# A change to a kernel

A Trainium2 kernel in raw Bass. Each change is traced through the code before it is run; then its result is given, and at the end why.

## The inputs

From the reference program:

~~~python
D_MODEL = 2048
BATCH = 1
SEQ = 256
DEPTH = 2
D_MIX = D_MODEL
GROUP_W = D_MIX // 4
EPS = 1e-6
ROPE_THETA = 10000.0
RET_HEADS = 4
RET_HD = GROUP_W // RET_HEADS
RET_CHUNK = 128
GLA_HEADS = 4
GLA_DK = GROUP_W // 2 // GLA_HEADS
GLA_DV = GROUP_W // GLA_HEADS
GLA_GATE_RANK = 16
GLA_TAU = 16.0
GLA_CHUNK = 64
POOL_GROUPS = 4
POOL_GW = GROUP_W // POOL_GROUPS
POOL_WINDOWS = (2, 4, 8, 16)
MLA_HEADS = 4
MLA_NOPE = 128
MLA_ROPE = 64
MLA_V = GROUP_W // MLA_HEADS
MLA_Q_RANK = D_MODEL // 4
MLA_KV_RANK = D_MODEL // 8
MLA_QBLOCK = 128
SPLIT_SIZES = (
    GROUP_W, GROUP_W, GROUP_W, GROUP_W,
    GLA_HEADS * GLA_DK, GLA_HEADS * GLA_DK, GROUP_W, GROUP_W,
    GLA_GATE_RANK, GLA_GATE_RANK,
    GROUP_W, GROUP_W,
    MLA_Q_RANK, MLA_KV_RANK, MLA_ROPE, GROUP_W,
)
IN_COLS = sum(SPLIT_SIZES)
kernel_name = "bidir_hybrid_headgroup_block"
_drawn_inputs = setup_inputs
def setup_inputs(seed: int = 0) -> dict:
    key = jax.random.key(seed)
    ks = jax.random.split(key, 20)
    f32 = jnp.float32
    def nrm(k, shape, scale):
        return jax.random.normal(k, shape, f32) * scale
    def gain(k, shape):
        return 1.0 + 0.02 * jax.random.normal(k, shape, f32)
    return {
        "x": jax.random.normal(ks[0], (BATCH, SEQ, D_MODEL), f32),
        "norm_g": gain(ks[1], (DEPTH, D_MODEL)),
        "w_in": nrm(ks[2], (DEPTH, D_MODEL, IN_COLS), D_MODEL ** -0.5),
        "ret_norm_g": gain(ks[3], (DEPTH, GROUP_W)),
        "gla_wa2_f": nrm(ks[4], (DEPTH, GLA_GATE_RANK, GLA_HEADS * GLA_DK), GLA_GATE_RANK ** -0.5),
        "gla_ba_f": nrm(ks[5], (DEPTH, GLA_HEADS * GLA_DK), 0.1),
        "gla_wa2_b": nrm(ks[6], (DEPTH, GLA_GATE_RANK, GLA_HEADS * GLA_DK), GLA_GATE_RANK ** -0.5),
        "gla_ba_b": nrm(ks[7], (DEPTH, GLA_HEADS * GLA_DK), 0.1),
        "gla_norm_g": gain(ks[8], (DEPTH, GROUP_W)),
        "pool_w": nrm(ks[9], (DEPTH, POOL_GROUPS, POOL_GW, POOL_GW), POOL_GW ** -0.5),
        "pool_scale": gain(ks[10], (DEPTH, GROUP_W)),
        "mla_q_norm_g": gain(ks[11], (DEPTH, MLA_Q_RANK)),
        "mla_wq_b": nrm(ks[12], (DEPTH, MLA_Q_RANK, MLA_HEADS * (MLA_NOPE + MLA_ROPE)), MLA_Q_RANK ** -0.5),
        "mla_kv_norm_g": gain(ks[13], (DEPTH, MLA_KV_RANK)),
        "mla_wkv_b": nrm(ks[14], (DEPTH, MLA_KV_RANK, MLA_HEADS * (MLA_NOPE + MLA_V)), MLA_KV_RANK ** -0.5),
        "mla_qk_norm_q": gain(ks[15], (DEPTH, MLA_NOPE + MLA_ROPE)),
        "mla_qk_norm_k": gain(ks[16], (DEPTH, MLA_NOPE + MLA_ROPE)),
        "w_out": nrm(ks[17], (DEPTH, D_MIX, D_MODEL), D_MIX ** -0.5),
    }
def setup_inputs(seed=0):
    import zlib
    import numpy as np
    out = dict(_drawn_inputs(seed))
    spreads = {}
    factors = {'ret_norm_g': 7.433,
     'gla_ba_f': 4.872,
     'gla_ba_b': 4.912,
     'gla_norm_g': 7.328,
     'pool_scale': 8.0,
     'mla_q_norm_g': 8.0,
     'mla_kv_norm_g': 8.0,
     'mla_qk_norm_q': 8.0,
     'mla_qk_norm_k': 8.0}
    for name, (base, spread) in spreads.items():
        noise = np.random.default_rng([zlib.crc32(name.encode()), seed]).standard_normal(out[name].shape)
        drawn = base * np.exp(spread * noise) if base else spread * noise
        out[name] = __import__('jax').numpy.asarray(drawn.astype(out[name].dtype))
    for name, factor in factors.items():
        out[name] = (out[name] * factor).astype(out[name].dtype)
    return out
~~~

## The kernel

This version passes the check below. Parts that the changes do not touch are left out, as marked.

~~~python
from contextlib import ExitStack
import concourse.bass as bass
from concourse import mybir
F32 = mybir.dt.float32
F32R = mybir.dt.float32r
I32 = mybir.dt.int32
ALU = mybir.AluOpType
ACT = mybir.ActivationFunctionType
AX_X = mybir.AxisListType.X
P = 128
D_MODEL, SEQ, DEPTH = 2048, 256, 2
MT = SEQ // P
KT = D_MODEL // P
GROUP_W = D_MODEL // 4
HEADS = 4
HD = GROUP_W // HEADS
GT = GROUP_W // P
EPS = 1e-6
GLA_DK, GLA_RANK, GLA_TAU, GLA_CHUNK = 64, 16, 16.0, 64
POOL_WINDOWS = (2, 4, 8, 16)
POOL_REACH = P + max(POOL_WINDOWS) // 2
NOPE, ROPE, Q_RANK, KV_RANK = 128, 64, 512, 256
QK_W = NOPE + ROPE
LAT_W = KV_RANK + 2 * GLA_RANK + ROPE
WA_ROW = 32
RING = 4
POOL_SPLITS = 3
GRAN = 2 * 512
SLOT = {"D": 0, "C": GT, "B": 2 * GT, "A": 3 * GT}
STAGES = {}
# ... lines 31 to 38 left out
ORDER = ([("mq", 8), ("lat", 8), ("mg", 8), ("pv", 2), ("wq0", 2), ("pv", 2), ("wq1", 2), ("pv", 2),
          ("wkv0", 2), ("pv", 1), ("wkv1", 2), ("pv", 1)]
         + [(n_, 8) for n_ in ("pg", "gqk", "gv", "gg", "rq", "rk", "rv", "rg", "out0", "out1", "out2", "out3")])
PAIR = {n_: i_ % 2 for i_, n_ in enumerate(
    ("mq", "lat", "mg", "pv", "pg", "gqk", "gv", "gg", "rq", "rk", "rv", "rg", "out0", "out1", "out2", "out3"))}
PAIR.update({n_: 0 for n_ in ("wq0", "wq1", "wkv0", "wkv1")})
PLAN, END, NTH = [], {}, {}
# ... lines 46 to 55 left out
PAIR_USES = tuple(used_)
GRANULES = len(PLAN)
PER_RING = GRANULES // RING
# ... lines 59 to 66 left out
CONST_W = nc_
G_NORM, G_Y, G_QN, G_KVN, G_QK = 0, KT, 2 * KT, 2 * KT + 4, 2 * KT + 6
GAIN_W = 2 * KT + 8
M_POOL, M_WA, M_ROPE = 0, GROUP_W, 2 * GROUP_W
MAT_W = 2 * GROUP_W + 2 * ROPE
class Signal:
    def __init__(self, sem, per_layer, primed):
        self.sem, self.per_layer, self.primed = sem, per_layer, primed
    def at(self, l, n):
        return self.sem, l * self.per_layer + (n + self.primed)
def build(nc, x_in, stream, mats_in, gains_in, consts_in, out):
    with ExitStack() as ctx:
        def sb(name, shape, dt=F32):
            return ctx.enter_context(nc.sbuf_tensor(name, shape, dt))
        def signal(name, per_layer, primed=0):
            return Signal(ctx.enter_context(nc.semaphore(name)), per_layer, primed)
# ... lines 83 to 87 left out
        yT_hi = sb("yT_hi", [P, KT, SEQ], F32R)
        yT_lo = sb("yT_lo", [P, KT, SEQ], F32R)
# ... lines 90 to 98 left out
        q_heads = sb("q_heads", [P, 2, 2, MT, 2, P])
# ... lines 100 to 103 left out
        def const(name):
            at, w = CONSTS[name]
            return consts[:, at:at + w]
        def area(at, width, pattern=None, **sizes):
            v = work[:, at:at + width]
            return v.rearrange(pattern, **sizes) if pattern else v
        zq = area(0, 1024, "p (m c) -> p m c", m=MT)
        zlat = area(1024, MT * LAT_W, "p (m c) -> p m c", m=MT)
        qr = area(1792, 512, "p (m h c) -> p m h c", m=MT, h=HEADS)
        q_sb = area(2304, 1536, "p (m h c) -> p m h c", m=MT, h=HEADS)
        probs = area(1792, 2048, "p (m h j) -> p m h j", m=MT, h=HEADS)
        kv_sb = area(3840, 2048, "p (m h c) -> p m h c", m=MT, h=HEADS)
        kr = area(5888, 512, "p (m h c) -> p m h c", m=MT, h=HEADS)
        sq_q = [area(0, 768), area(6400, 768)]
        sq_k = [area(0, 512), area(7936, 512)]
        rot_d = area(7424, 512, "p (m h c) -> p m h c", m=MT, h=HEADS)
        kpe = area(768, 128, "p (m c) -> p m c", m=MT)
        kpe_x = area(896, 128, "p (m c) -> p m c", m=MT)
        krT = area(0, 512, "p (a t) -> p a t", a=2)
        probsT = area(512, 1024, "p (b j t) -> p b j t", b=2, j=MT)
        u = area(6400, 1024, "p (m c) -> p m c", m=MT)
        pooledT = area(7424, 1024, "p (g t) -> p g t", g=4)
        zb = area(0, 1024, "p (m a c) -> p m a c", m=MT, a=2)
        v_b = area(1024, 1024, "p (m c) -> p m c", m=MT)
        la = area(2048, 1024, "p (m c) -> p m c", m=MT)
        score_b = area(2048, 1024, "p (m h i) -> p m h i", m=MT, h=HEADS)
        e_pos = area(3072, 1024, "p (d f t) -> p d f t", d=2, f=2)
        e_neg = area(4096, 1024, "p (d f t) -> p d f t", d=2, f=2)
        sq_b = area(4096, 512)
        e_rem = area(5120, 1024, "p (m d c) -> p m d c", m=MT, d=2)
        picked = area(7680, 512, "p (h i) -> p h i", h=HEADS)
# ... lines 135 to 145 left out
        def stats(n):
            at = [next(cols) for _ in range(n)][0]
            return stat[:, at:at + n]
        def stats_d(n):
            at = [next(cols_d) for _ in range(n)][0]
            return work[:, at:at + n]
# ... lines 152 to 161 left out
        pair = [[ctx.enter_context(nc.psum_tensor(f"pair{a}{m}", [P, 512], F32)) for m in range(MT)]
                for a in range(2)]
        bank = [ctx.enter_context(nc.psum_tensor(f"bank{b}", [P, 512], F32)) for b in range(4)]
# ... lines 165 to 175 left out
        cleared = signal("cleared", 0)
# ... lines 177 to 190 left out
        lk_filled, lkT_rounded, lkT_ready = signal("lk_filled", 1), signal("lkT_rounded", 2), signal("lkT_ready", 2)
        aT_filled, aT_ready = signal("aT_filled", 1), signal("aT_ready", 1)
        gate0_ready, gate1_ready = signal("gate0_ready", 2 * MT), signal("gate1_ready", 2 * MT)
        q_ready, kv_ready = signal("q_ready", 2 * MT), signal("kv_ready", 2 * MT)
        q_squared, q_ms_ready, q_rs_ready = signal("q_squared", MT), signal("q_ms_ready", 1), signal("q_rs_ready", 1)
        k_squared, k_ms_ready, k_rs_ready = signal("k_squared", MT), signal("k_ms_ready", 1), signal("k_rs_ready", 1)
        q_sq_read = signal("q_sq_read", 4)
        ob_sq_read, oa_sq_read = signal("ob_sq_read", 2), signal("oa_sq_read", 2)
        q_scaled, k_scaled = signal("q_scaled", MT), signal("k_scaled", 1)
        q_turned, k_turned = signal("q_turned", 1), signal("k_turned", 1)
        tq_filled, qT_rounded, qT_ready = signal("tq_filled", 2), signal("qT_rounded", 2), signal("qT_ready", 2)
        tk_filled, kT_rounded, kT_ready = signal("tk_filled", 2), signal("kT_rounded", 2), signal("kT_ready", 2)
        tr_filled, qr_ready, krT_ready = signal("tr_filled", 2), signal("qr_ready", 2), signal("krT_ready", 1)
        sd_filled, top_ready, probs_ready = signal("sd_filled", 4), signal("top_ready", 4), signal("probs_ready", 8)
        inv_ready = signal("inv_ready", 1)
        pt_filled, probsT_ready, pv_done = signal("pt_filled", 4), signal("probsT_ready", 4), signal("pv_done", 4)
        yD_ready, yD_filled = signal("yD_ready", 8), signal("yD_filled", 2)
        yTD_rounded, yTD_ready = signal("yTD_rounded", 4), signal("yTD_ready", 4)
        u_ready, cp_filled, pooled_ready = signal("u_ready", MT), signal("cp_filled", 2), signal("pooled_ready", 2)
        cm_filled, yC_ready, yC_filled = signal("cm_filled", 2, primed=1), signal("yC_ready", 2), signal("yC_filled", 2)
        yTC_rounded, yTC_ready = signal("yTC_rounded", 4), signal("yTC_ready", 4)
        zb_ready, v_b_ready = signal("zb_ready", MT), signal("v_b_ready", MT)
        la_filled, soft_ready, la_ready = signal("la_filled", 2), signal("soft_ready", 2), signal("la_ready", 2, primed=1)
        cum_filled, e_ready = signal("cum_filled", 2), signal("e_ready", 4)
        rem_filled, e_rem_ready = signal("rem_filled", 2), signal("e_rem_ready", 2)
# ... lines 216 to 225 left out
        aq_filled, qT_a_ready = signal("aq_filled", 2), signal("qT_a_ready", 2)
        ak_filled, kT_a_ready = signal("ak_filled", 2), signal("kT_a_ready", 2)
        sa_filled, score_a_ready = signal("sa_filled", 4), signal("score_a_ready", 4)
        oa_filled, oa_squared, oa_ms_ready, oa_rs_ready = (
            signal("oa_filled", 2), signal("oa_squared", 2), signal("oa_ms_ready", 1), signal("oa_rs_ready", 1))
        yA_ready, yA_filled = signal("yA_ready", 8, primed=1), signal("yA_filled", 2)
        yTA_rounded, yTA_ready = signal("yTA_rounded", 4, primed=1), signal("yTA_ready", 4, primed=1)
        def bcast(ap, axis, n):
            shape = list(ap.shape)
            assert shape[axis] == 1
            shape[axis] = n
            return ap.broadcast_to(shape)
        def per_head(s):
            return s.rearrange("p (m h o) -> p m h o", m=MT, o=1)
        block = ctx.enter_context(nc.Block())
        @block.sync
        def _(sp):
            sp.dma_start(x[:, :, 0:512], x_in.rearrange("(m p) (c n) -> c p m n", p=P, c=4)[0]
                         ).then_inc(x_loaded[0].sem, 16)
            with sp.Fori(0, DEPTH) as l:
                with sp.Fori(0, PER_RING) as k:
                    for r in range(RING):
                        sp.wait_ge(*split[r].at(l, k))
                        sp.dma_start(raw[r][:], stream[l, k, r]).then_inc(loaded[r].sem, 16)
            for c in range(4):
# ... lines 251 to 256 left out
        def _(pe):
# ... lines 258 to 261 left out
            with pe.Fori(0, DEPTH) as l:
                pos = [0]
                def granules(upto):
                    for j in range(pos[0], upto):
                        name, slots = PLAN[j]
                        width, src, base, n_slots, per = STAGES[name]
                        a, r = PAIR[name], j % RING
                        first = slots[0] == base
                        if first:
                            pe.wait_ge(*taken[a].at(l, MT * NTH[name]))
                        if name == "wq0" and first:
                            pe.wait_ge(*lqT_ready.at(l, 4))
                        if name == "wkv0" and first:
                            pe.wait_ge(*lkT_ready.at(l, 2))
                        if name == "out0" and slots[0] % GT == 0:
                            pe.wait_ge(*(yTD_ready, yTC_ready, yTB_ready, yTA_ready)[slots[0] // GT].at(l, 4))
                        t_hi, t_lo = (xT_hi, xT_lo) if src == "x" else (yT_hi, yT_lo)
                        def product(i, m, x_part, w_part, last=False):
                            return nc.tensor.matmul(
                                pair[a][m][:, 0:width], x_part[:, slots[i], m * P:(m + 1) * P],
                                w_part[r][:, i * 512:i * 512 + width],
                                start=(slots[i] == base and x_part is t_hi and w_part is hi), stop=last)
                        each = [(i, m) for i in range(per) for m in range(MT)]
                        if name == "mq":
                            pe.wait_ge(*rounded[r].at(l, j // RING + 1))
                            pe.wait_ge(*xT_rounded.at(l, slots[-1] + 1))
                            for i, m in each:
                                product(i, m, t_hi, hi)
                            pe.wait_ge(*xT_ready.at(l, slots[-1] + 1))
                        pe.wait_ge(*split[r].at(l, j // RING + 1))
                        ends = slots[-1] == base + n_slots - 1
                        if name.startswith("out") and ends:
                            each.sort(key=lambda im: im[1])
                        for i, m in each:
                            if name != "mq":
                                product(i, m, t_hi, hi)
                            product(i, m, t_hi, lo)
                            mm = product(i, m, t_lo, hi, last=ends and i == per - 1)
                            if name.startswith("out") and ends and (i, m) == (per - 1, 0):
                                mm.then_inc(half_out.sem, 1)
                        mm.then_inc(multiplied[r].sem, 1)
                    assert pos[0] <= upto
                    pos[0] = upto
                def turn(b, tiles):
                    for i, tile in enumerate(tiles):
                        t = nc.tensor.transpose(bank[b][:, i * P:(i + 1) * P], tile, ident)
                    return t
                def turn_x(f):
                    turn(f % 4, [x[:, m, kt * P:(kt + 1) * P] for kt in (2 * f, 2 * f + 1)
                                 for m in range(MT)]).then_inc(x_filled.sem, 1)
# ... lines 312 to 346 left out
                turn(0, [qr[:, m, 2 * a:2 * a + 2, :].rearrange("p h c -> p (h c)") for a in range(2)
                         for m in range(MT)]).then_inc(tr_filled.sem, 1)
                granules(46)
                for f in range(2):
# ... lines 351 to 354 left out
                granules(47)
                pe.wait_ge(*k_turned.at(l, 1))
                pe.wait_ge(*qT_ready.at(l, 2))
                turn(1, [kr[:, m, 2 * a:2 * a + 2, :].rearrange("p h c -> p (h c)") for a in range(2)
                         for m in range(MT)]).then_inc(tr_filled.sem, 1)
                granules(49)
                def scores_d(m):
                    for f in range(2):
                        b = (2 + 2 * m + f) % 4
                        if m == 0:
                            pe.wait_ge(*kT_ready.at(l, f + 1))
                        else:
                            pe.wait_ge(*(qr_ready, krT_ready)[f].at(l, (2, 1)[f]))
                        if m == 0 and f == 0:
                            pe.wait_ge(*qT_ready.at(l, 2))
                            pe.wait_ge(*kT_ready.at(l, 2))
                            pe.wait_ge(*qr_ready.at(l, 2))
                            pe.wait_ge(*krT_ready.at(l, 1))
                        for i, h in enumerate((2 * f, 2 * f + 1)):
                            acc = bank[b][:, i * SEQ:(i + 1) * SEQ]
                            q_hi = yT_hi[:, SLOT["B"] + h, m * P:(m + 1) * P]
                            q_lo = yT_lo[:, SLOT["B"] + h, m * P:(m + 1) * P]
                            k_hi, k_lo = yT_hi[:, SLOT["A"] + h, :], yT_lo[:, SLOT["A"] + h, :]
                            nc.tensor.matmul(acc, q_hi, k_hi, start=True, stop=False)
                            nc.tensor.matmul(acc, q_hi, k_lo, start=False, stop=False)
                            nc.tensor.matmul(acc, q_lo, k_hi, start=False, stop=False)
                            mm = nc.tensor.matmul(acc, q_heads[:, 0, f, m, i, :], krT[:, f, :],
                                                  start=False, stop=True)
                        mm.then_inc(sd_filled.sem, 1)
                scores_d(0)
                granules(50)
                scores_d(1)
                granules(54)
                def turn_probs(h):
                    b = 2 + h % 2
                    if h < 2:
                        pe.wait_ge(*probs_ready.at(l, 8))
                    else:
                        pe.wait_ge(*probsT_ready.at(l, h - 1))
                    turn(b, [probs[:, m, h, j * P:(j + 1) * P] for j in range(MT)
                             for m in range(MT)]).then_inc(pt_filled.sem, 1)
                def times_v(h):
                    pe.wait_ge(*probsT_ready.at(l, h + 1))
                    for m in range(MT):
                        for j in range(MT):
                            mm = nc.tensor.matmul(bank[m][:, h * HD:(h + 1) * HD],
                                                  probsT[:, h % 2, j, m * P:(m + 1) * P],
                                                  kv_sb[:, j, h, NOPE:NOPE + HD],
                                                  start=(h == 0 and j == 0), stop=(h == 3 and j == 1),
                                                  skip_group_check=True)
                    mm.then_inc(pv_done.sem, 1)
                turn_probs(0)
                turn_probs(1)
# ... lines 408 to 416 left out
                def turn_y(b0, y, filled):
                    for f in range(2):
                        turn(b0 + f, [y[:, m, kt * P:(kt + 1) * P] for kt in (2 * f, 2 * f + 1)
                                      for m in range(MT)]).then_inc(filled.sem, 1)
# ... lines 421 to 426 left out
                for f in range(2):
                    for i, g in enumerate((2 * f, 2 * f + 1)):
# ... lines 429 to 431 left out
                        mm = nc.tensor.matmul(acc[:, SEQ - POOL_REACH:SEQ], u[:, 1, g * P:(g + 1) * P],
                                              band[:, g, 1, :], start=False, stop=True,
                                              skip_group_check=True)
                    mm.then_inc(cp_filled.sem, 1)
                granules(63)
                pe.wait_ge(*pooled_ready.at(l, 2))
                pe.wait_ge(*yTD_ready.at(l, 4))
                pe.wait_ge(*mats_loaded.at(l, 16))
                for m in range(MT):
                    for g in range(4):
                        mm = nc.tensor.matmul(bank[2 + m][:, g * P:(g + 1) * P],
                                              pooledT[:, g, m * P:(m + 1) * P],
                                              mats[:, M_POOL + g * P:M_POOL + (g + 1) * P],
                                              start=True, stop=True)
                    mm.then_inc(cm_filled.sem, 1)
                granules(65)
                pe.wait_ge(*yC_ready.at(l, 2))
                turn_y(0, gate1, yC_filled)
                pe.wait_ge(*aT_ready.at(l, 1))
                for m in range(MT):
                    nc.tensor.matmul(bank[2 + m][:], aT[:, m, :], mats[:, M_WA:M_WA + GROUP_W],
                                     start=True, stop=True).then_inc(la_filled.sem, 1)
                granules(72)
                pe.wait_ge(*la_ready.at(l, 2))
                pe.wait_ge(*yTC_ready.at(l, 4))
                for d, tri in enumerate(("tri_f", "tri_b")):
                    for f in range(2):
                        for m in range(MT):
                            at = d * 2 * P + f * P
                            mm = nc.tensor.matmul(bank[d][:, f * SEQ + m * P:f * SEQ + (m + 1) * P],
                                                  la[:, m, at:at + P], const(tri), start=True, stop=True)
                    mm.then_inc(cum_filled.sem, 1)
                for m in range(MT):
                    nc.tensor.matmul(bank[2 + m][:, 0:2 * P], const("after"), la[:, m, 0:2 * P],
                                     start=True, stop=True)
                    nc.tensor.matmul(bank[2 + m][:, 2 * P:4 * P], const("before"), la[:, m, 2 * P:4 * P],
                                     start=True, stop=True).then_inc(rem_filled.sem, 1)
                granules(75)
                pe.wait_ge(*zb_ready.at(l, MT))
# ... lines 471 to 475 left out
                def scores_b(m):
                    for d in range(2):
                        if m == 0:
                            pe.wait_ge(*e_rem_ready.at(l, d + 1))
                        for f in range(2):
                            mm = nc.tensor.matmul(
                                bank[(2 + 2 * m + d) % 4][:, f * SEQ:(f + 1) * SEQ],
                                e_neg[:, d, f, m * P:(m + 1) * P],
                                q_heads[:, d, f, m].rearrange("p i t -> p (i t)"), start=True, stop=True)
                        mm.then_inc(sb_filled.sem, 1)
                pe.wait_ge(*q_b_ready.at(l, 4))
                pe.wait_ge(*k_b_ready.at(l, 2))
# ... lines 488 to 490 left out
                def outer_kv(m):
                    pe.wait_ge(*k_dec_ready.at(l, 2 * m + 2))
                    pe.wait_ge(*picked_ready.at(l, 2 * m + 2))
                    for d in range(2):
                        for h in range(HEADS):
                            mm = nc.tensor.matmul(bank[(2 + 2 * m + d) % 4][:, h * HD:(h + 1) * HD],
                                                  k_dec[:, d, h], v_b[:, m, h * HD:(h + 1) * HD],
                                                  start=True, stop=True)
                        mm.then_inc(kv_filled.sem, 1)
                pe.wait_ge(*v_b_ready.at(l, MT))
                outer_kv(0)
# ... lines 502 to 540 left out
                for h in range(HEADS):
# ... lines 542 to 548 left out
                    for j in range(MT):
                        mm = nc.tensor.matmul(bank[h][:, j * SEQ:(j + 1) * SEQ],
                                              kT_a[:, h, j * P:(j + 1) * P], qT_a[:, h, :],
                                              start=True, stop=True)
                    mm.then_inc(sa_filled.sem, 1)
                granules(102)
                pe.wait_ge(*v_a_ready.at(l, MT))
                pe.wait_ge(*score_a_ready.at(l, 4))
                for m in range(MT):
                    for h in range(HEADS):
                        for j in range(MT):
                            mm = nc.tensor.matmul(bank[m][:, h * HD:(h + 1) * HD],
# ... lines 561 to 563 left out
                                                  skip_group_check=True)
                    mm.then_inc(oa_filled.sem, 1)
                granules(109)
                pe.wait_ge(*yA_ready.at(l, 8))
# ... lines 568 to 570 left out
        def _(act):
# ... lines 572 to 577 left out
            with act.Fori(0, DEPTH) as l:
                pos, step = [0], [0]
                def splits(upto):
                    for j in range(pos[0], upto):
                        r = j % RING
                        act.wait_ge(*loaded[r].at(l, 16 * (j // RING + 1)))
                        act.wait_ge(*multiplied[r].at(l, j // RING))
                        per, width = len(PLAN[j][1]), STAGES[PLAN[j][0]][0]
                        cut = [t[r][:].rearrange("p (i n) -> p i n", i=2)[:, 0:per, 0:width] for t in (hi, raw)]
                        nc.scalar.activation(cut[0], cut[1], ACT.Copy).then_inc(rounded[r].sem, 1)
                    assert pos[0] <= upto
                    pos[0] = upto
                def chained(ins):
                    step[0] += 1
                    ins.then_inc(act_step.sem, 1)
                    act.wait_ge(*act_step.at(l, step[0]))
                def stage_done(name):
                    act.wait_ge(*multiplied[(END[name] - 1) % RING].at(l, (END[name] - 1) // RING + 1))
                def take(name, dst, rs, ready, func=ACT.Copy, cols=512):
                    stage_done(name)
                    a = PAIR[name]
                    for m in range(MT):
                        nc.scalar.activation(dst(m), pair[a][m][:, 0:cols], func,
                                             scale=rs[:, m:m + 1]).then_inc(ready.sem, 1)
                    act.wait_ge(*ready.at(l, take_n[name]))
                    for m in range(MT):
                        act.sem_inc(taken[a].sem, 1)
                take_n = {"mq": 2, "lat": 2, "mg": 2, "wq0": 2, "wq1": 4, "wkv0": 2, "wkv1": 4, "pv": 2,
                          "pg": 2, "gqk": 2, "gv": 2, "gg": 4, "rq": 2, "rk": 2, "rv": 2, "rg": 4}
                def round_tiles(f0, filled, rounded_, dst, b0, gain, n_banks=2, slot0=0):
                    for f in range(n_banks):
                        act.wait_ge(*filled.at(l, f0 + f + 1))
                        for i in range(2):
                            kt = 2 * f + i
                            nc.scalar.activation(dst[:, slot0 + kt, :], bank[(b0 + f) % 4][:, i * SEQ:(i + 1) * SEQ],
                                                 ACT.Copy, scale=gains[:, gain + kt:gain + kt + 1]
                                                 ).then_inc(rounded_.sem, 1)
                def square_x(c):
                    act.wait_ge(x_loaded[c].sem, 16)
                    act.wait_ge(*added[c].at(l, 0))
                    if c > 0:
                        act.wait_ge(*x_squared.at(l, 2 * c))
                    for m in range(MT):
                        nc.scalar.activation(gate0[:, m, :], x[:, m, c * 512:(c + 1) * 512], ACT.Square,
                                             accum_out=x_sq[:, m, c:c + 1]).then_inc(x_squared.sem, 1)
                act.wait_ge(cleared.sem, 1)
                nc.scalar.activation(table_loader[:, 0:1], minus_half[:, 0:1], ACT.Copy)
                splits(1)
# ... lines 626 to 654 left out
                act.wait_ge(*aT_filled.at(l, 1))
                act.wait_ge(cleared.sem, 5)
                nc.scalar.activation(aT[32:64, :, :], bank[3][32:64, 0:MT * P].rearrange("p (m t) -> p m t", m=MT),
                                     ACT.Copy).then_inc(aT_ready.sem, 1)
                splits(26)
                act.wait_ge(*lk_squared.at(l, 2 * MT))
# ... lines 661 to 678 left out
                    act.wait_ge(*q_sq_read.at(l, 2))
                    nc.scalar.activation(sq_k[m].rearrange("p (h c) -> p h c", h=HEADS),
                                         kv_sb[:, m, :, 0:NOPE], ACT.Square).then_inc(k_squared.sem, 1)
                take("pv", lambda m: u[:, m, :], x_rs, u_ready)
                splits(43)
                for f in range(2):
                    act.wait_ge(*tq_filled.at(l, f + 1))
                    nc.scalar.activation(yT_hi[:, SLOT["B"] + 2 * f:SLOT["B"] + 2 * f + 2, :].rearrange("p h t -> p (h t)"),
                                         bank[f][:], ACT.Copy, scale=gains[:, G_QK:G_QK + 1]
                                         ).then_inc(qT_rounded.sem, 1)
                splits(46)
                act.wait_ge(*tr_filled.at(l, 1))
                act.wait_ge(cleared.sem, 5)
                for i in range(2):
                    nc.scalar.activation(q_heads[64 * i:64 * i + 64, 0, :, :, i, :],
                                         bank[0][64 * i:64 * i + 64, :].rearrange("p (a m t) -> p a m t", a=2, m=MT),
                                         ACT.Copy).then_inc(qr_ready.sem, 1)
                splits(48)
                for f in range(2):
                    act.wait_ge(*tk_filled.at(l, f + 1))
                    nc.scalar.activation(yT_hi[:, SLOT["A"] + 2 * f:SLOT["A"] + 2 * f + 2, :].rearrange("p h t -> p (h t)"),
                                         bank[2 + f][:], ACT.Copy, scale=gains[:, G_QK + 1:G_QK + 2]
                                         ).then_inc(kT_rounded.sem, 1)
                splits(49)
                act.wait_ge(*tr_filled.at(l, 2))
                nc.scalar.activation(krT[:].rearrange("p a t -> p (a t)"), bank[1][:], ACT.Copy
                                     ).then_inc(krT_ready.sem, 1)
                for m in range(MT):
                    splits(52 + m)
                    for f in range(2):
                        n = 2 * m + f
                        act.wait_ge(*top_ready.at(l, n + 1))
                        for i in range(2):
                            h = 2 * f + i
                            at = m * HEADS + h
                            nc.scalar.activation(probs[:, m, h, :], bank[(2 + n) % 4][:, i * SEQ:(i + 1) * SEQ],
                                                 ACT.Exp, bias=neg_top[:, at:at + 1], scale=QK_W ** -0.5,
                                                 accum_out=p_sum[:, at:at + 1]).then_inc(probs_ready.sem, 1)
                splits(54)
# ... lines 718 to 722 left out
                round_tiles(0, yD_filled, yTD_rounded, yT_hi, 2, G_Y + SLOT["D"], slot0=SLOT["D"])
                for f in range(2):
                    act.wait_ge(*cp_filled.at(l, f + 1))
                    nc.scalar.activation(pooledT[:, 2 * f:2 * f + 2, :].rearrange("p g t -> p (g t)"), bank[f][:],
                                         ACT.Copy).then_inc(pooled_ready.sem, 1)
                splits(67)
                round_tiles(0, yC_filled, yTC_rounded, yT_hi, 0, G_Y + SLOT["C"], slot0=SLOT["C"])
# ... lines 730 to 786 left out
                for f in range(2):
                    act.wait_ge(*aq_filled.at(l, f + 1))
                    nc.scalar.activation(qT_a[:, 2 * f:2 * f + 2, :].rearrange("p h t -> p (h t)"), bank[f][:],
                                         ACT.Copy).then_inc(qT_a_ready.sem, 1)
                splits(97)
                for f in range(2):
                    act.wait_ge(*ak_filled.at(l, f + 1))
                    nc.scalar.activation(kT_a[:, 2 * f:2 * f + 2, :].rearrange("p h t -> p (h t)"), bank[2 + f][:],
                                         ACT.Copy).then_inc(kT_a_ready.sem, 1)
                splits(98)
                take("rv", lambda m: v_a[:, m, :], x_rs, v_a_ready)
# ... lines 798 to 810 left out
        def _(dve):
# ... lines 812 to 815 left out
            with dve.Fori(0, DEPTH) as l:
                pos, step = [POOL_SPLITS], [0]
                def splits(upto):
                    for j in range(pos[0], upto):
                        r = j % RING
                        dve.wait_ge(*rounded[r].at(l, j // RING + 1))
                        per, width = len(PLAN[j][1]), STAGES[PLAN[j][0]][0]
                        cut = [t[r][:].rearrange("p (i n) -> p i n", i=2)[:, 0:per, 0:width] for t in (lo, raw, hi)]
                        nc.vector.tensor_tensor(cut[0], cut[1], cut[2].bitcast(F32), ALU.subtract
                                                ).then_inc(split[r].sem, 1)
                    assert pos[0] <= upto
                    pos[0] = upto
                def chained(ins):
                    step[0] += 1
                    ins.then_inc(dve_step.sem, 1)
                    dve.wait_ge(*dve_step.at(l, step[0]))
                def lo_tiles(rounded_, ready, dst_hi, dst_lo, b0, gain, n_banks=2, slot0=0, r0=0):
                    for f in range(n_banks):
                        dve.wait_ge(*rounded_.at(l, r0 + 2 * f + 2))
                        for i in range(2):
                            kt = 2 * f + i
                            nc.vector.scalar_tensor_tensor(
                                out=dst_lo[:, slot0 + kt, :], in0=bank[(b0 + f) % 4][:, i * SEQ:(i + 1) * SEQ],
                                scalar=gains[:, gain + kt:gain + kt + 1], in1=dst_hi[:, slot0 + kt, :].bitcast(F32),
                                op0=ALU.mult, op1=ALU.subtract).then_inc(ready.sem, 1)
                def mean_square(sq, ms, width, ready):
                    nc.vector.tensor_scalar(ms, sq, 1.0 / width, EPS, ALU.mult, ALU.add).then_inc(ready.sem, 1)
# ... lines 843 to 883 left out
                def table(which, part, n):
                    return bcast(rope_tab[:, which, part].rearrange("p m (o c) -> p m o c", o=1), 2, n)
# ... lines 886 to 904 left out
                def lo_pair(rounded_, ready, b0, slot0, gain):
                    for f in range(2):
                        dve.wait_ge(*rounded_.at(l, f + 1))
                        at = slice(slot0 + 2 * f, slot0 + 2 * f + 2)
                        nc.vector.scalar_tensor_tensor(
                            out=yT_lo[:, at, :].rearrange("p h t -> p (h t)"), in0=bank[b0 + f][:],
                            scalar=gains[:, gain:gain + 1],
                            in1=yT_hi[:, at, :].rearrange("p h t -> p (h t)").bitcast(F32),
                            op0=ALU.mult, op1=ALU.subtract).then_inc(ready.sem, 1)
                lo_pair(qT_rounded, qT_ready, 0, SLOT["B"], G_QK)
                splits(45)
                dve.wait_ge(*k_rs_ready.at(l, 1))
                nc.vector.tensor_tensor(kv_sb[:, :, :, 0:NOPE], kv_sb[:, :, :, 0:NOPE], bcast(per_head(k_rs), 3, NOPE),
                                        ALU.mult).then_inc(k_scaled.sem, 1)
                splits(46)
                zpe = zlat[:, :, LAT_W - ROPE:LAT_W]
                chained(nc.vector.tensor_tensor(kpe[:], zpe, rope_tab[:, 1, 0], ALU.mult))
                for a in range(2):
                    chained(nc.vector.tensor_tensor(kpe_x[:, :, a * half:(a + 1) * half],
                                                    zpe[:, :, (1 - a) * half:(2 - a) * half],
                                                    rope_tab[:, 1, 1, :, a * half:(a + 1) * half], ALU.mult))
                chained(nc.vector.tensor_tensor(kpe[:], kpe[:], kpe_x[:], ALU.add))
                nc.vector.tensor_tensor(kr[:], bcast(kpe[:].rearrange("p m (o c) -> p m o c", o=1), 2, HEADS),
                                        bcast(per_head(k_rs), 3, ROPE), ALU.mult).then_inc(k_turned.sem, 1)
                splits(48)
                lo_pair(kT_rounded, kT_ready, 2, SLOT["A"], G_QK + 1)
                for m in range(MT):
                    splits(52 + m)
                    for f in range(2):
                        n = 2 * m + f
                        dve.wait_ge(*sd_filled.at(l, n + 1))
                        at = slice(2 * n, 2 * n + 2)
                        chained(nc.vector.tensor_reduce(top[:, at], bank[(2 + n) % 4][:].rearrange("p (h j) -> p h j", h=2),
                                                        AX_X, ALU.max))
                        nc.vector.tensor_scalar(neg_top[:, at], top[:, at], -QK_W ** -0.5, None, ALU.mult
                                                ).then_inc(top_ready.sem, 1)
                splits(55)
                dve.wait_ge(*probs_ready.at(l, 8))
                nc.vector.reciprocal(p_inv, p_sum).then_inc(inv_ready.sem, 1)
                def keep_probsT(h):
                    dve.wait_ge(*pt_filled.at(l, h + 1))
                    if h >= 2:
                        dve.wait_ge(*pv_done.at(l, h - 1))
                    nc.vector.tensor_copy(probsT[:, h % 2].rearrange("p j t -> p (j t)"), bank[2 + h % 2][:]
                                          ).then_inc(probsT_ready.sem, 1)
# ... lines 950 to 958 left out
                def gated(b, y, m, scales, ready):
                    for h in range(HEADS):
                        at = slice(h * HD, (h + 1) * HD)
                        nc.vector.scalar_tensor_tensor(
                            out=y[:, m, at], in0=bank[b][:, at], scalar=scales[:, m * HEADS + h:m * HEADS + h + 1],
                            in1=y[:, m, at], op0=ALU.mult, op1=ALU.mult).then_inc(ready.sem, 1)
# ... lines 965 to 967 left out
                lo_tiles(yTD_rounded, yTD_ready, yT_hi, yT_lo, 2, G_Y + SLOT["D"], slot0=SLOT["D"])
# ... lines 969 to 975 left out
                lo_tiles(yTC_rounded, yTC_ready, yT_hi, yT_lo, 0, G_Y + SLOT["C"], slot0=SLOT["C"])
                splits(70)
                for m in range(MT):
                    dve.wait_ge(*soft_ready.at(l, m + 1))
                    nc.vector.scalar_tensor_tensor(out=la[:, m, :], in0=bank[2 + m][:], scalar=0.0, in1=la[:, m, :],
                                                   op0=ALU.min, op1=ALU.subtract).then_inc(la_ready.sem, 1)
                splits(76)
                dve.wait_ge(*tb_filled.at(l, 1))
# ... lines 984 to 1000 left out
                def decay_k(m):
                    for c in range(2):
                        rows = slice(64 * c, 64 * c + 64)
                        nc.vector.tensor_tensor(
                            k_dec[rows, :, :, 64 * c:64 * c + 64],
                            bcast(zb[rows, m, 1:2, :].rearrange("p o (h k) -> p o h k", h=HEADS), 1, 2),
                            e_rem[rows, m].rearrange("p d (h k) -> p d h k", h=HEADS), ALU.mult
                            ).then_inc(k_dec_ready.sem, 1)
                splits(78)
                dve.wait_ge(*e_rem_ready.at(l, 2))
                dve.wait_ge(cleared.sem, 5)
                decay_k(0)
                dve.wait_ge(*bits_ready.at(l, 2))
                def pick(m):
                    for d, dst in enumerate((score_b[:, m], picked)):
                        dve.wait_ge(*sb_filled.at(l, 2 * m + d + 1))
                        if m == 1 and d == 1:
                            dve.wait_ge(*score_b_ready.at(l, 1))
                        nc.vector.tensor_tensor(
                            dst.bitcast(I32), bank[(2 + 2 * m + d) % 4][:].rearrange("p (h i) -> p h i", h=HEADS).bitcast(I32),
                            bcast(keep_bits[:, d:d + 1, :], 1, HEADS), ALU.bitwise_and).then_inc(picked_ready.sem, 1)
                    dve.wait_ge(*picked_ready.at(l, 2 * m + 2))
                    nc.vector.tensor_tensor(score_b[:, m], score_b[:, m], picked[:], ALU.add
                                            ).then_inc(score_b_ready.sem, 1)
# ... lines 1025 to 1043 left out
                def head_squares(sq, m, squared, read):
                    dve.wait_ge(*squared.at(l, m + 1))
                    nc.vector.tensor_reduce(o_sq[:, m * HEADS:(m + 1) * HEADS], sq.rearrange("p (h c) -> p h c", h=HEADS),
                                            AX_X, ALU.add).then_inc(read.sem, 1)
# ... lines 1048 to 1058 left out
                    def tab(name, n):
                        return bcast(const(name).rearrange("p (m o c) -> p m o c", m=MT, o=1), 2, n)
# ... lines 1061 to 1134 left out
                def rsqrt(ms, rs, ms_ready, rs_ready):
                    pool.wait_ge(*ms_ready.at(l, 1))
                    n = ms.shape[1]
                    pool.tensor_tensor(rs, ms, minus_half[:, 0:n], ALU.pow).then_inc(rs_ready.sem, 1)
# ... lines 1139 to 1167 left out
    def put(name, value):
        at, w = CONSTS[name]
        c[:, at:at + w] = np.asarray(value, np.float64).reshape(P, w)
    i = np.arange(P)
    k, t = i[:, None], i[None, :]
    same = (k // GLA_CHUNK) == (t // GLA_CHUNK)
# ... lines 1174 to 1186 left out
    def angles(dim):
        inv = (1.0 / (np.float32(10000.0) ** (np.arange(0, dim, 2, dtype=np.float32) / np.float32(dim)))).astype(np.float32)
        a = (np.arange(SEQ, dtype=np.float32)[:, None] * inv[None, :]).astype(np.float64)
        return a.reshape(MT, P, dim // 2).transpose(1, 0, 2)
# ... lines 1191 to 1210 left out
    at = dict(zip(names, np.cumsum((0,) + widths[:-1])))
# ... lines 1212 to 1216 left out
        for name, (width, src, base, n_slots, per) in STAGES.items():
# ... lines 1218 to 1229 left out
    def columns(v):
        return v.reshape(-1, P).T
# ... lines 1232 to 1249 left out
def kernel(**inputs):
    import numpy as np
    import concourse.bacc as bacc
    from concourse.bass_utils import run_bass_kernel_spmd
    arrays = lay_out({n: np.asarray(v) for n, v in inputs.items()})
    arrays = {n: np.ascontiguousarray(v) for n, v in arrays.items()}
    nc = bacc.Bacc("TRN2", target_bir_lowering=False, num_devices=1)
    args = [nc.dram_tensor(n, v.shape, F32, kind="ExternalInput").ap() for n, v in arrays.items()]
    out = nc.dram_tensor("out", (SEQ, D_MODEL), F32, kind="ExternalOutput").ap()
    build(nc, *args, out)
    result = run_bass_kernel_spmd(nc, [arrays], core_ids=[0])
    return result.results[0]["out"].reshape(1, SEQ, D_MODEL)
~~~

## The check

Each version is built for the chip and then run in the instruction-level simulator with its race detector on. The run must end, and the outputs must be finite and agree with the reference within bounds. A version can fail by a data race, a semaphore race, a deadlock, NaN or inf, wrong values, a read of memory that it has not written, or a refusal by the build. The simulator fills memory that was never written with NaN and refuses most reads of bytes that still belong to an earlier tile.

## Change 1, to the kernel above

~~~diff
--- before.py
+++ after.py
@@ -119,7 +119,6 @@
         rot_d = area(7424, 512, "p (m h c) -> p m h c", m=MT, h=HEADS)
         kpe = area(768, 128, "p (m c) -> p m c", m=MT)
         kpe_x = area(896, 128, "p (m c) -> p m c", m=MT)
-        krT = area(0, 512, "p (a t) -> p a t", a=2)
         probsT = area(512, 1024, "p (b j t) -> p b j t", b=2, j=MT)
         u = area(6400, 1024, "p (m c) -> p m c", m=MT)
         pooledT = area(7424, 1024, "p (g t) -> p g t", g=4)
@@ -200,7 +199,8 @@
         q_turned, k_turned = signal("q_turned", 1), signal("k_turned", 1)
         tq_filled, qT_rounded, qT_ready = signal("tq_filled", 2), signal("qT_rounded", 2), signal("qT_ready", 2)
         tk_filled, kT_rounded, kT_ready = signal("tk_filled", 2), signal("kT_rounded", 2), signal("kT_ready", 2)
-        tr_filled, qr_ready, krT_ready = signal("tr_filled", 2), signal("qr_ready", 2), signal("krT_ready", 1)
+        tr_filled, qr_rounded, kr_rounded = signal("tr_filled", 2), signal("qr_rounded", 2), signal("kr_rounded", 4)
+        qr_ready, kr_ready = signal("qr_ready", 2), signal("kr_ready", 2)
         sd_filled, top_ready, probs_ready = signal("sd_filled", 4), signal("top_ready", 4), signal("probs_ready", 8)
         inv_ready = signal("inv_ready", 1)
         pt_filled, probsT_ready, pv_done = signal("pt_filled", 4), signal("probsT_ready", 4), signal("pv_done", 4)
@@ -235,6 +235,10 @@
             assert shape[axis] == 1
             shape[axis] = n
             return ap.broadcast_to(shape)
+        def rotary(slot, i, half):
+            return yT_hi[64 * half:64 * half + 64, slot + i:slot + 4:2, :]
+        def bank_rows(b, i):
+            return bank[b][64 * i:64 * i + 64, :].rearrange("p (f t) -> p f t", f=2)
         def per_head(s):
             return s.rearrange("p (m h o) -> p m h o", m=MT, o=1)
         block = ctx.enter_context(nc.Block())
@@ -364,12 +368,12 @@
                         if m == 0:
                             pe.wait_ge(*kT_ready.at(l, f + 1))
                         else:
-                            pe.wait_ge(*(qr_ready, krT_ready)[f].at(l, (2, 1)[f]))
+                            pe.wait_ge(*(qr_ready, kr_ready)[f].at(l, 2))
                         if m == 0 and f == 0:
                             pe.wait_ge(*qT_ready.at(l, 2))
                             pe.wait_ge(*kT_ready.at(l, 2))
                             pe.wait_ge(*qr_ready.at(l, 2))
-                            pe.wait_ge(*krT_ready.at(l, 1))
+                            pe.wait_ge(*kr_ready.at(l, 2))
                         for i, h in enumerate((2 * f, 2 * f + 1)):
                             acc = bank[b][:, i * SEQ:(i + 1) * SEQ]
                             q_hi = yT_hi[:, SLOT["B"] + h, m * P:(m + 1) * P]
@@ -378,8 +382,11 @@
                             nc.tensor.matmul(acc, q_hi, k_hi, start=True, stop=False)
                             nc.tensor.matmul(acc, q_hi, k_lo, start=False, stop=False)
                             nc.tensor.matmul(acc, q_lo, k_hi, start=False, stop=False)
-                            mm = nc.tensor.matmul(acc, q_heads[:, 0, f, m, i, :], krT[:, f, :],
-                                                  start=False, stop=True)
+                            nc.tensor.matmul(acc, yT_hi[:, SLOT["D"] + h, m * P:(m + 1) * P],
+                                             yT_hi[:, SLOT["C"] + h, :], start=False, stop=False)
+                            rows = slice(64 * i, 64 * i + 64)
+                            mm = nc.tensor.matmul(acc, yT_hi[rows, SLOT["D"] + h, m * P:(m + 1) * P],
+                                                  yT_lo[rows, SLOT["D"] + f, :], start=False, stop=True)
                         mm.then_inc(sd_filled.sem, 1)
                 scores_d(0)
                 granules(50)
@@ -688,11 +695,8 @@
                                          ).then_inc(qT_rounded.sem, 1)
                 splits(46)
                 act.wait_ge(*tr_filled.at(l, 1))
-                act.wait_ge(cleared.sem, 5)
                 for i in range(2):
-                    nc.scalar.activation(q_heads[64 * i:64 * i + 64, 0, :, :, i, :],
-                                         bank[0][64 * i:64 * i + 64, :].rearrange("p (a m t) -> p a m t", a=2, m=MT),
-                                         ACT.Copy).then_inc(qr_ready.sem, 1)
+                    nc.scalar.activation(rotary(SLOT["D"], i, i), bank_rows(0, i), ACT.Copy).then_inc(qr_rounded.sem, 1)
                 splits(48)
                 for f in range(2):
                     act.wait_ge(*tk_filled.at(l, f + 1))
@@ -701,8 +705,10 @@
                                          ).then_inc(kT_rounded.sem, 1)
                 splits(49)
                 act.wait_ge(*tr_filled.at(l, 2))
-                nc.scalar.activation(krT[:].rearrange("p a t -> p (a t)"), bank[1][:], ACT.Copy
-                                     ).then_inc(krT_ready.sem, 1)
+                for i in range(2):
+                    for half in (i, 1 - i):
+                        nc.scalar.activation(rotary(SLOT["C"], i, half), bank_rows(1, i), ACT.Copy
+                                             ).then_inc(kr_rounded.sem, 1)
                 for m in range(MT):
                     splits(52 + m)
                     for f in range(2):
@@ -926,8 +932,21 @@
                 chained(nc.vector.tensor_tensor(kpe[:], kpe[:], kpe_x[:], ALU.add))
                 nc.vector.tensor_tensor(kr[:], bcast(kpe[:].rearrange("p m (o c) -> p m o c", o=1), 2, HEADS),
                                         bcast(per_head(k_rs), 3, ROPE), ALU.mult).then_inc(k_turned.sem, 1)
+                splits(47)
+                dve.wait_ge(*qr_rounded.at(l, 2))
+                for i in range(2):
+                    nc.vector.tensor_tensor(rotary(SLOT["D"], i, 1 - i), bank_rows(0, i),
+                                            rotary(SLOT["D"], i, i).bitcast(F32), ALU.subtract
+                                            ).then_inc(qr_ready.sem, 1)
                 splits(48)
                 lo_pair(kT_rounded, kT_ready, 2, SLOT["A"], G_QK + 1)
+                splits(49)
+                dve.wait_ge(*kr_rounded.at(l, 4))
+                for i in range(2):
+                    rows = slice(64 * i, 64 * i + 64)
+                    nc.vector.tensor_tensor(yT_lo[rows, SLOT["D"]:SLOT["D"] + 2, :], bank_rows(1, i),
+                                            rotary(SLOT["C"], i, i).bitcast(F32), ALU.subtract
+                                            ).then_inc(kr_ready.sem, 1)
                 for m in range(MT):
                     splits(52 + m)
                     for f in range(2):
~~~

### Trace

1. The hunks in order.
- a. Removes the `krT` view (`work` columns 0 to 511).
- b. Signals: `krT_ready` goes. `qr_rounded` (2 per layer), `kr_rounded` (4) and `kr_ready` (2) come in. `qr_ready` stays at 2.
- c. Adds `rotary(slot, i, half)`, partitions 64·half onward of `yT_hi` slots `slot+i` and `slot+i+2`, and `bank_rows(b, i)`, 64 partitions of `bank[b]` as [64, 2, 256].
- d. `scores_d` waits on `kr_ready` 2 in place of `krT_ready` 1.
- e. The rotary matmul becomes two: K=128 over `yT_hi` slots D+h and C+h, then K=64 over `yT_hi[rows, D+h]` and `yT_lo[rows, D+f]`.
- f. ScalarE copies `bank[0]` into `yT_hi` slots 0 to 3 and drops the `cleared` 5 wait.
- g. ScalarE copies `bank[1]` into `yT_hi` slots 4 to 7, four copies.
- h. VectorE adds two subtract pairs, one into `yT_hi` slots 0 to 3 and one into `yT_lo` slots 0 and 1.

2. Layout and values. `SLOT` gives D=0, C=4, B=8, A=12. `turn(0, ...)` puts tile (a, m) at columns (2a+m)·128, with partitions (head 2a+i, c) at 64i+c. So `bank_rows(0, i)[:, f]` is head 2f+i over 256 tokens. `rotary(0, 0, ·)` is slots 0 and 2, and `rotary(0, 1, ·)` is slots 1 and 3, which is slot D+h for h=2f+i. Shapes are [64, 2, 256] on both sides.
- Slot D+h: half i gets q_hi from ScalarE, half 1−i gets q_lo from VectorE. All 128 partitions are written.
- Slot C+h: both halves get k_hi.
- The K=128 matmul gives q_hi·k_hi + q_lo·k_hi.
- The K=64 matmul takes q_hi at `rows` and `yT_lo[rows, f]`, which VectorE fills with k_lo of head 2f+i. For h=3: f=1, i=1, rows 64 to 127, slot 1, written on trip i=1.
The sum lacks only q_lo·k_lo, the same term the nope part leaves out, so the algebra holds and every read byte has a writer.

3. Semaphore counts. `qr_rounded` gets 2 increments, `kr_rounded` 4, `qr_ready` 2 and `kr_ready` 2, each equal to its per-layer constant. In layer 1 the waits are 4, 8, 4 and 4, and each is the full total. No partial count is waited on.

4. Can the new waits deadlock? VectorE runs `splits(47)`, which needs `rounded` of granule 46. ScalarE stops at `splits(46)`, waits `tr_filled` 1, copies and then runs `splits(48)`. `tr_filled` 1 is issued before `granules(46)` on TensorE, so both `qr_rounded` and granule 46 arrive. `k_turned` precedes these lines on VectorE, so `turn(1)` is not held. `splits(49)` on VectorE needs ScalarE's `splits(49)`, which comes before its wait on `tr_filled` 2. `granules(49)` needs `split` of granule 48, issued before `dve.wait_ge(*kr_rounded.at(l, 4))`. `pos` rises 46, 47, 48, 49, 52, so the assert holds. No cycle appears.

5. PSUM banks. VectorE reads `bank[0]` after `qr_rounded` 2 and `bank[1]` after `kr_rounded` 4, so ScalarE's reads of each bank are complete. TensorE next writes `bank[0]` in `scores_d(1)` f=0, b=(2+2+0)%4=0, behind `qr_ready` 2. It writes `bank[1]` at f=1 behind `kr_ready` 2. Both signals now come from VectorE, the last reader, and those waits close the bank reuse.

6. Who else uses slots 0 to 7? `STAGES` (lines 31 to 38) is left out, so the slots that `wq0` to `wkv1` read are not printed. Their sources are the y tiles, gated by `lqT_ready` 4 and `lkT_ready` 2. From `ORDER`: mq 0–7, lat 8–15, mg 16–23, pv 24–25, wq0 26–27, pv, wq1 30–31, pv, wkv0 34–35, pv 36, wkv1 37–38, pv 39. The ScalarE writes follow `splits(46)`, which waits `multiplied` up to granule 41, and TensorE matmuls complete in program order. The VectorE writes follow `qr_rounded` and `kr_rounded`. Those earlier reads, and the previous layer's `out` reads, are therefore finished. Later, `round_tiles` for D waits `yD_filled` and for C waits `yC_filled`. Both are TensorE increments issued after `scores_d(1)`, so the overwrite comes after the score reads.

7. The removed `act.wait_ge(cleared.sem, 5)` guarded the zero halves of `q_heads`, which this block no longer touches. ScalarE still waits `cleared` 5 before the `aT` copy earlier in its stream. TensorE's later `q_heads` read in `scores_b` is behind `qr_ready`, which follows `qr_rounded`, which follows that wait. The writers of `q_heads` for the GLA part are left out. Removing `krT` only drops accesses to `work` 0 to 511.

8. Neighbours on each engine. The four ScalarE copies in hunk g write (slots 4,6; half 0), (4,6; half 1), (5,7; half 1), (5,7; half 0), which are disjoint. The VectorE q pair writes slots 0,2 half 1 and slots 1,3 half 0, and reads the other halves, which ScalarE wrote. The k pair writes disjoint partitions of `yT_lo`. No same-engine read follows a write without a wait.

9. Operand legality on ScalarE and VectorE. Some instructions start input and output at different partitions, 0 against 64. The Trainium skill, "VectorE: DVE Perf Modes", states the refusal for SBUF inputs whose start partitions differ. Here in0 is PSUM and only in1 is SBUF, and both inputs start at 64i. On an output shifted by 64 partitions, the Trainium skill does not say it is refused, and its model of held instructions treats output quadrants separately from input quadrants. This stays a build risk. All writes into `F32R` tiles come from compute instructions.

10. The K=64 matmul. Both operands start at 64i, so the row position is 0 or 64, as tile positions require. The output is `bank[b]` partitions 0 to 127. It follows a K=128 matmul in the same accumulation group, with `start=False`, onto bits that the group's first matmul set. Is this two row tiles in one bank at once? The Trainium skill, "PSUM — Partial Sum Buffer", gives the collision for different row tiles of one tiling mode. For f=0, the i=0 tile (rows 0–63) and the i=1 tile (rows 64–127) both write `bank[2]`, but four full-height matmuls stand between them, each using the rows of both. The next bank's i=0 tile is also four matmuls away. The adjacent pair is full-height against half-height on overlapping rows. The i=1 group's `start=True` clears bits only after the i=0 group has issued its last matmul.

11. Weighing. Values, counts, bank reuse and slot reuse all close on printed lines. The riskiest new access is the early write into `yT_hi` slots 0 to 7, closed by the `multiplied` wait inside `splits(46)`. The bank reads are closed by `pe.wait_ge(*(qr_ready, kr_ready)[f].at(l, 2))`. What remains is a possible build refusal over the partition-shifted outputs or the K=64 float32r tile inside a full-height group, then a bank-conflict report on that tile. Neither is certain, so the forecast is a pass.

Verdict before the run: it passes the check (chance of passing: 62 in 100).

### Result

The version failed with a data race.

~~~text
PsumBankConflict: PSUM bank conflict (core 0): PE WRITE(bank2) and the earlier PE WRITE(bank2) both use PSUM bank 6, partitions 0-31, and nothing orders them: the earlier instruction is PE instruction #639 and engine PE is only synchronized with PE instructions through #610. PSUM collision: two Tensor Engine matmuls from different row tiles (stationary operands at SBUF partitions 0 and 64, tiling mode 64x128) write the same PSUM bank quadrant (partitions 0-127 and 0-127) without ordering. The PE array runs different row tiles of one tiling mode concurrently; on trn2 this is NRT error 1004 (PSUM_COLLISION) at 4 or more fp32 columns per matmul and silently wrong sums at 1-2 columns.
Prior Instruction I-981 :  PE Matmult out=[dt.float32@bank2_set:[[512, 128], [1, 256]]] in=[dt.float32r@yT_lo_set:[[4096, 64], [1, 256]], dt.float32r@yT_hi_set:[[4096, 64], [1, 128]]] start_tensor_calc=False stop_tensor_calc=True tile_size=(64, 128) tile_position=(0, 0) 
Current Instruction I-986 :  PE Matmult out=[dt.float32@bank2_set+256:[[512, 128], [1, 256]]] in=[dt.float32r@yT_lo_set+262144:[[4096, 64], [1, 256]], dt.float32r@yT_hi_set+262400:[[4096, 64], [1, 128]]] start_tensor_calc=False stop_tensor_calc=True tile_size=(64, 128) tile_position=(64, 0)  update:S[sd_filled]++1
~~~

## Trying a fix

The message names two TensorE writes to `bank2`: I-981, K=64 at `tile_position=(0, 0)`, and I-986, K=64 at (64, 0), output 256 columns further on. They are the i=0 and i=1 passes of `scores_d(0)`, f=0, through the new `yT_hi[rows, SLOT["D"] + h, ...]` matmul. Different row tiles need ordering; PE is synchronized only through #610, while the earlier write is #639. Step 10's four full-height matmuls between them supply no such ordering. The same pair recurs for every m and f. A repair must use one full-height tile or wait between the tiles. Full height needs k_lo of head h on both halves of `yT_lo[:, SLOT["D"] + h, :]`, so VectorE must write four slots and `kr_ready` must count four. No TensorE self-wait is then needed.

~~~diff
--- before.py
+++ after.py
@@ -201,5 +201,5 @@
         tk_filled, kT_rounded, kT_ready = signal("tk_filled", 2), signal("kT_rounded", 2), signal("kT_ready", 2)
         tr_filled, qr_rounded, kr_rounded = signal("tr_filled", 2), signal("qr_rounded", 2), signal("kr_rounded", 4)
-        qr_ready, kr_ready = signal("qr_ready", 2), signal("kr_ready", 2)
+        qr_ready, kr_ready = signal("qr_ready", 2), signal("kr_ready", 4)
         sd_filled, top_ready, probs_ready = signal("sd_filled", 4), signal("top_ready", 4), signal("probs_ready", 8)
         inv_ready = signal("inv_ready", 1)
@@ -369,10 +369,10 @@
                             pe.wait_ge(*kT_ready.at(l, f + 1))
                         else:
-                            pe.wait_ge(*(qr_ready, kr_ready)[f].at(l, 2))
+                            pe.wait_ge(*(qr_ready, kr_ready)[f].at(l, (2, 4)[f]))
                         if m == 0 and f == 0:
                             pe.wait_ge(*qT_ready.at(l, 2))
                             pe.wait_ge(*kT_ready.at(l, 2))
                             pe.wait_ge(*qr_ready.at(l, 2))
-                            pe.wait_ge(*kr_ready.at(l, 2))
+                            pe.wait_ge(*kr_ready.at(l, 4))
                         for i, h in enumerate((2 * f, 2 * f + 1)):
                             acc = bank[b][:, i * SEQ:(i + 1) * SEQ]
@@ -385,7 +385,6 @@
                             nc.tensor.matmul(acc, yT_hi[:, SLOT["D"] + h, m * P:(m + 1) * P],
                                              yT_hi[:, SLOT["C"] + h, :], start=False, stop=False)
-                            rows = slice(64 * i, 64 * i + 64)
-                            mm = nc.tensor.matmul(acc, yT_hi[rows, SLOT["D"] + h, m * P:(m + 1) * P],
-                                                  yT_lo[rows, SLOT["D"] + f, :], start=False, stop=True)
+                            mm = nc.tensor.matmul(acc, yT_hi[:, SLOT["D"] + h, m * P:(m + 1) * P],
+                                                  yT_lo[:, SLOT["D"] + h, :], start=False, stop=True)
                         mm.then_inc(sd_filled.sem, 1)
                 scores_d(0)
@@ -944,8 +943,8 @@
                 dve.wait_ge(*kr_rounded.at(l, 4))
                 for i in range(2):
-                    rows = slice(64 * i, 64 * i + 64)
-                    nc.vector.tensor_tensor(yT_lo[rows, SLOT["D"]:SLOT["D"] + 2, :], bank_rows(1, i),
-                                            rotary(SLOT["C"], i, i).bitcast(F32), ALU.subtract
-                                            ).then_inc(kr_ready.sem, 1)
+                    for side in range(2):
+                        nc.vector.tensor_tensor(
+                            yT_lo[64 * side:64 * side + 64, SLOT["D"] + i:SLOT["D"] + 4:2, :], bank_rows(1, i),
+                            rotary(SLOT["C"], i, i).bitcast(F32), ALU.subtract).then_inc(kr_ready.sem, 1)
                 for m in range(MT):
                     splits(52 + m)
~~~

Every `scores_d` matmul now has K=128, so no two row tiles meet in a bank. The four subtracts fill both halves of `yT_lo` slots 0 to 3; the added product is q_lo·k_lo, a true term of the score. Both waits take the full count of 4. The new risk is `yT_lo` slots 2 and 3, whose earlier readers likely match those of the `yT_hi` slots already overwritten. A later hidden fault remains possible, but a pass is favoured. Chance of passing: 85 in 100.

The patched version passed the check.

The run confirms that full-height matmuls remove the fault; the patched version was not run on a chip. It cures, giving up the half-height product for two more VectorE subtracts. Two claims are too strong. "must use one full-height tile or wait": separate banks would also do. "Full height needs k_lo of head h on both halves": zeros facing q_lo would also do. The earlier readers of `yT_lo` slots 2 and 3 were guessed, since `STAGES` (lines 31 to 38) is left out.

## Why change 1 failed

The rule is on the PSUM page that step 10 cites: different row tiles may not access one bank at the same time, and software has to synchronise them; separate columns do not help. Before the change every matmul in `scores_d` was 128 rows high, so there were no row tiles to order. Harm on a chip is unsettled: that page reports error 1004, measured for two TensorE writes from different row tiles of one tiling mode at four or more fp32 columns per matmul, but this program was not run there.

The trace in hindsight. Step 10 named the very pair and then dismissed it: "four full-height matmuls stand between them, each using the rows of both." The count of four is right. The step assumed that intervening matmuls on the same array rows order the two tiles, which treats issue order as ordering. The check asks for a synchronisation.

The page that step 10 cited puts that synchronisation on software. The printed loop `for i, h in enumerate((2 * f, 2 * f + 1))` has no wait between trips, and the only increment, `mm.then_inc(sd_filled.sem, 1)`, comes after both tiles. Step 11 ranked this below a build refusal. The partition-shifted outputs feared in step 9 also stand in the patched version, and both versions built.

To carry over. When a change adds a matmul whose operands are sliced to part of the partitions, list its row position and PSUM bank on each loop trip. Two different row positions of one tiling mode writing the same bank quadrant need a semaphore wait or an explicit drain between them or separate banks, unless full-height products replace them as in the patch; separate columns and intervening full-height matmuls did not satisfy the check.
